# A change to a kernel

A Trainium2 kernel in Tile for eight cores. Each change is traced through the code before it is run; then its result is given, and at the end why.

## The inputs

From the reference program:

~~~python
D_MODEL = 1024
BATCH = 1
SEQ = 512
DEPTH = 2
N_MIXERS = 2
N_A = (DEPTH + 1) // 2
N_B = DEPTH // 2
D_FF = 2816
LRU_WIDTH = D_MODEL
LRU_HEADS = 16
LRU_HEAD_DIM = LRU_WIDTH // LRU_HEADS
LRU_C = 8.0
CONV_WIDTH = 4
SG_WIDTH = D_MODEL
SG_HEADS = 8
SG_HEAD_DIM = SG_WIDTH // SG_HEADS
CHUNK = 128
NORM_EPS = 1e-6
kernel_name = "hybrid_rglru_chunked_gmlp_macaron"
_drawn_inputs = setup_float32
def setup_float32(seed: int = 0) -> dict:
    key = jax.random.key(0)
    ks = jax.random.split(key, 32)
    f32 = jnp.float32
    def nrm(k, shape, fan_in):
        return jax.random.normal(k, shape, f32) * (fan_in ** -0.5)
    def gain(k, shape):
        return 1.0 + 0.05 * jax.random.normal(k, shape, f32)
    def small(k, shape):
        return 0.01 * jax.random.normal(k, shape, f32)
    x = jax.random.normal(ks[0], (BATCH, SEQ, D_MODEL), f32)
    a0 = jax.random.uniform(ks[14], (N_A, LRU_WIDTH), f32, 0.9, 0.999)
    p0 = a0 ** (1.0 / LRU_C)
    rec_lambda = jnp.log(p0) - jnp.log1p(-p0)
    return {
        "x": x,
        "ffn1_norm": gain(ks[1], (DEPTH, D_MODEL)),
        "ffn1_w_in": nrm(ks[2], (DEPTH, D_MODEL, 2 * D_FF), D_MODEL),
        "ffn1_w_out": nrm(ks[3], (DEPTH, D_FF, D_MODEL), D_FF),
        "mix_norm": gain(ks[4], (DEPTH, D_MODEL)),
        "ffn2_norm": gain(ks[5], (DEPTH, D_MODEL)),
        "ffn2_w_in": nrm(ks[6], (DEPTH, D_MODEL, 2 * D_FF), D_MODEL),
        "ffn2_w_out": nrm(ks[7], (DEPTH, D_FF, D_MODEL), D_FF),
        "rec_w_in": nrm(ks[8], (N_A, D_MODEL, 2 * LRU_WIDTH), D_MODEL),
        "rec_conv_w": nrm(ks[9], (N_A, CONV_WIDTH, LRU_WIDTH), CONV_WIDTH),
        "rec_conv_b": small(ks[10], (N_A, LRU_WIDTH)),
        "rec_gate_a_w": nrm(ks[11], (N_A, LRU_HEADS, LRU_HEAD_DIM, LRU_HEAD_DIM), LRU_HEAD_DIM),
        "rec_gate_a_b": small(ks[12], (N_A, LRU_HEADS, LRU_HEAD_DIM)),
        "rec_gate_x_w": nrm(ks[13], (N_A, LRU_HEADS, LRU_HEAD_DIM, LRU_HEAD_DIM), LRU_HEAD_DIM),
        "rec_gate_x_b": small(ks[15], (N_A, LRU_HEADS, LRU_HEAD_DIM)),
        "rec_lambda": rec_lambda,
        "rec_w_out": nrm(ks[16], (N_A, LRU_WIDTH, D_MODEL), LRU_WIDTH),
        "sg_w_in": nrm(ks[17], (N_B, D_MODEL, 2 * SG_WIDTH), D_MODEL),
        "sg_v_norm": gain(ks[18], (N_B, SG_WIDTH)),
        "sg_w_s": nrm(ks[19], (N_B, SG_HEADS, CHUNK, CHUNK), CHUNK),
        "sg_b_s": 1.0 + 0.1 * jax.random.normal(ks[20], (N_B, SG_HEADS, CHUNK), f32),
        "sg_w_out": nrm(ks[21], (N_B, SG_WIDTH, D_MODEL), SG_WIDTH),
        "final_norm": gain(ks[22], (D_MODEL,)),
    }
def setup_float32(seed=0):
    import zlib
    import numpy as np
    out = dict(_drawn_inputs(seed))
    spreads = {}
    factors = {'rec_gate_a_b': 48.25, 'rec_gate_x_b': 32.603, 'sg_v_norm': 3.62}
    for name, (base, spread) in spreads.items():
        noise = np.random.default_rng([zlib.crc32(name.encode()), seed]).standard_normal(out[name].shape)
        drawn = base * np.exp(spread * noise) if base else spread * noise
        out[name] = __import__('jax').numpy.asarray(drawn.astype(out[name].dtype))
    for name, factor in factors.items():
        out[name] = (out[name] * factor).astype(out[name].dtype)
    return out
def setup_inputs():
    return {k: jnp.asarray(v).astype(jnp.bfloat16) for k, v in setup_float32(0).items()}
~~~

## The kernel

This version passes the check below.

~~~python
from concourse import mybir
import concourse.bass as bass
from concourse.masks import make_identity
BF = mybir.dt.bfloat16
F32 = mybir.dt.float32
I32 = mybir.dt.int32
ALU = mybir.AluOpType
ACTF = mybir.ActivationFunctionType
AX = mybir.AxisListType
NCH = 4
T = 128
D = 1024
KT = 8
FF = 352
EPS = 1e-6
NS = 6
MAGIC = 1597463007.0
GROUP = [list(range(8))]
ALL = ("core_a", "core_b", "hbm")
def input_shard_spec():
    return {
        "ffn1_w_out": (None, ALL, None),
        "ffn2_w_out": (None, ALL, None),
        "rec_conv_w": (None, None, ALL),
        "rec_conv_b": (None, ALL),
        "rec_gate_a_w": (None, ALL, None, None),
        "rec_gate_a_b": (None, ALL, None),
        "rec_gate_x_w": (None, ALL, None, None),
        "rec_gate_x_b": (None, ALL, None),
        "rec_lambda": (None, ALL),
        "rec_w_out": (None, ALL, None),
        "sg_v_norm": (None, ALL),
        "sg_w_s": (None, ALL, None, None),
        "sg_b_s": (None, ALL, None),
        "sg_w_out": (None, ALL, None),
    }
class Buf:
    def __init__(self, pool, tag, shape, dt, bufs):
        self.pool, self.tag, self.shape, self.dt, self.bufs = pool, tag, shape, dt, bufs
        self.t = None
        self.users = 0
        self.taken = False
    def __getitem__(self, k):
        return self.t[k]
class Op:
    __slots__ = ("eng", "dur", "fn", "deps", "lat", "key", "bufs", "end", "n", "succ", "ready", "idx", "tail")
class Plan:
    SAME = {"PE": 0.0, "ACT": 0.13, "DVE": 0.13, "POOL": 0.06, "SP": 0.0}
    def __init__(self):
        self.ops = []
    def op(self, eng, dur, fn, deps=(), bufs=(), lat=0.0, c=0, bonus=0.0):
        o = Op()
        o.eng, o.dur, o.fn, o.lat = eng, dur, fn, lat
        o.deps = [d for d in deps if d is not None]
        o.bufs = list(bufs)
        for b in o.bufs:
            b.users += 1
        o.key = bonus - 5.0 * c
        o.end = None
        o.succ = []
        o.idx = len(self.ops)
        self.ops.append(o)
        return o
    def _delay(self, a, b):
        if a.eng == b.eng and a.lat == 0.0:
            return self.SAME[a.eng]
        return 0.2 + a.lat
    def run(self):
        for o in self.ops:
            o.n = len(o.deps)
            o.ready = 0.0
            for d in o.deps:
                d.succ.append(o)
        for o in reversed(self.ops):
            o.tail = o.dur + max([self._delay(o, s) + s.tail for s in o.succ], default=0.0)
        cand = [o for o in self.ops if o.n == 0]
        free = {e: 0.0 for e in self.SAME}
        slots = {}
        left = {}
        releases = []
        now = 0.0
        done = 0
        events = []
        while done < len(self.ops):
            for r in [r for r in releases if r[0] <= now + 1e-9]:
                slots[r[1]] -= 1
                releases.remove(r)
            progressed = True
            while progressed:
                progressed = False
                for e in free:
                    if free[e] > now + 1e-9:
                        continue
                    best = None
                    for o in cand:
                        if o.eng != e or o.ready > now + 1e-9:
                            continue
                        need = {}
                        for b in o.bufs:
                            if not b.taken:
                                need[b.tag] = need.get(b.tag, 0) + 1
                        lim = {b.tag: b.bufs for b in o.bufs}
                        if any(slots.get(t, 0) + k > lim[t] for t, k in need.items()):
                            continue
                        if best is None or o.tail + o.key > best.tail + best.key:
                            best = o
                    if best is None:
                        continue
                    o = best
                    cand.remove(o)
                    for b in o.bufs:
                        if not b.taken:
                            b.taken = True
                            slots[b.tag] = slots.get(b.tag, 0) + 1
                            b.t = b.pool.tile(b.shape, b.dt, name=b.tag, tag=b.tag, bufs=b.bufs)
                            left[id(b)] = b.users
                    o.fn()
                    o.end = now + o.dur
                    free[e] = o.end
                    for b in o.bufs:
                        left[id(b)] -= 1
                        if left[id(b)] == 0:
                            releases.append((o.end + 0.2, b.tag))
                            events.append(o.end + 0.2)
                    events.append(o.end)
                    for s in o.succ:
                        s.n -= 1
                        t = o.end + self._delay(o, s)
                        s.ready = max(s.ready, t)
                        if s.n == 0:
                            cand.append(s)
                            events.append(s.ready)
                    done += 1
                    progressed = True
            later = [t for t in events if t > now + 1e-9]
            if not later:
                assert done == len(self.ops), "schedule stuck"
                break
            now = min(later)
            events = later
        return max(o.end + o.lat for o in self.ops)
def kernel(tc, ins, outs):
    nc = tc.nc
    out = outs[0]
    pid = nc.sync.partition_id()
    pid_act = nc.scalar.partition_id()
    with (
        tc.sbuf_pool(name="wt", bufs=1) as wp,
        tc.sbuf_pool(name="wk", bufs=1) as wk,
        tc.psum_pool(name="ps", bufs=1) as pp,
        tc.manual_schedule(),
    ):
        build(tc, nc, ins, out, pid, pid_act, wp, wk, pp)
def build(tc, nc, ins, out, pid, pid_act, wp, wk, pp):
    act_, dve, pe, pool, sp = nc.scalar, nc.vector, nc.tensor, nc.gpsimd, nc.sync
    x0 = wp.tile([128, D], BF, name="x0")
    hn0 = wp.tile([128, KT, T], BF, name="hn0")
    n1 = wp.tile([16, 128], BF, name="n1")
    prA = wp.tile([24, 128], BF, name="prA")
    prB = wp.tile([24, 128], BF, name="prB")
    xown = wp.tile([64, D], BF, name="xown")
    warm = wp.tile([128, 512], BF, name="warm")
    dummy = wp.tile([128, 1], F32, name="dummy")
    dve.memset(warm[:], 0.0)
    dve.memset(dummy[:], 0.0)
    sp.dma_start(out=x0[:], in_=ins["x"][0, 0:T, :])
    act_.dma_start(out=n1[:], in_=ins["ffn1_norm"].rearrange("l (k p) -> (l k) p", p=128))
    for c in range(NCH):
        act_.dma_start(out=xown[c * 16:(c + 1) * 16, :], in_=ins["x"][0, bass.ds(pid_act * 16 + c * T, 16), :])
    act_.activation(dummy[:], dummy[:], ACTF.Silu)
    win, wout, mwin, mwout = {}, {}, {}, {}
    for key in ("f10", "f20", "f11", "f21"):
        win[key] = wp.tile([128, KT, 2, 384], BF, name=f"wi_{key}")
        wout[key] = wp.tile([128, 3, D], BF, name=f"wo_{key}")
    for key in ("rec", "sg"):
        mwin[key] = wp.tile([128, KT, 2, 128], BF, name=f"mwi_{key}")
        mwout[key] = wp.tile([128, D], BF, name=f"mwo_{key}")
    ident = wp.tile([128, 128], BF, name="ident")
    make_identity(nc, ident[:])
    for key in ("f10", "f20", "f11", "f21"):
        dve.memset(win[key][:, :, :, FF:384], 0.0)
    paced = []
    def load(out, in_, pace=True):
        d = sp.dma_start(out=out, in_=in_)
        if pace:
            if len(paced) >= 2:
                tc.add_manual_dep(d.ins, paced[-2].ins.name, mybir.DependencyInfo(
                    mybir.DependencyClass.Sync, mybir.DependencyReason.DATA), reason="pace")
            paced.append(d)
    def load_in(key, wi, l, gu, hh, pace=True):
        src = wi[l].rearrange("(k p) f -> p k f", p=128)
        load(win[key][:, hh * 4:(hh + 1) * 4, gu, 0:FF],
             src[:, hh * 4:(hh + 1) * 4, bass.ds(pid * FF + gu * 2816, FF)], pace)
    def load_out(key, wo, l, pace=True):
        load(wout[key][:, 0:2, :], wo[l, 0:256, :].rearrange("(k p) d -> p k d", p=128), pace)
        load(wout[key][0:96, 2, :], wo[l, 256:352, :], pace)
    def load_mix(key, wi, wo):
        src = wi[0].rearrange("(k p) f -> p k f", p=128)
        for gu in range(2):
            load(mwin[key][:, :, gu, :], src[:, :, bass.ds(pid * 128 + gu * 1024, 128)])
        load(mwout[key][:], wo[0])
    def load_ffn(key, wi, wo, l, pace=True):
        for gu in range(2):
            for hh in range(2):
                load_in(key, wi, l, gu, hh, pace)
        load_out(key, wo, l, pace)
    w1i, w1o, w2i, w2o = ins["ffn1_w_in"], ins["ffn1_w_out"], ins["ffn2_w_in"], ins["ffn2_w_out"]
    load_ffn("f10", w1i, w1o, 0, False)
    load_mix("rec", ins["rec_w_in"], ins["rec_w_out"])
    load(prB[0:16, :], ins["ffn2_norm"].rearrange("l (k p) -> (l k) p", p=128))
    load(prB[16:24, :], ins["final_norm"].rearrange("(k p) -> k p", p=128))
    load_ffn("f20", w2i, w2o, 0)
    load_ffn("f11", w1i, w1o, 1)
    load_mix("sg", ins["sg_w_in"], ins["sg_w_out"])
    wsraw = wp.tile([128, 128], BF, name="wsraw")
    bs = wp.tile([1, 128], BF, name="bs")
    gv = wp.tile([128, 128], BF, name="gv")
    load(wsraw[:], ins["sg_w_s"][0, 0])
    load(bs[:], ins["sg_b_s"][0])
    load(gv[:], ins["sg_v_norm"][0:1, :].broadcast_to([128, 128]))
    load_ffn("f21", w2i, w2o, 1)
    ones = wp.tile([128, 128], BF, name="ones")
    dve.memset(ones[:], 1.0 / D)
    epst = wp.tile([128, 16], BF, name="epst")
    dve.memset(epst[:], 0.0)
    hi = 1.02519989013671875e-3
    dve.memset(epst[0:1, :], hi)
    dve.memset(epst[32:33, :], EPS * D - hi)
    gw = wp.tile([128, 256], BF, name="gw")
    dve.memset(gw[:], 0.0)
    one1 = wp.tile([1, 128], BF, name="one1")
    dve.memset(one1[:], 1.0)
    rbuf = wp.tile([128, 3 + NCH * T], BF, name="rbuf")
    dve.memset(rbuf[:, 0:3], 0.0)
    hscan = [wp.tile([128, T], F32, name=f"hs{c}") for c in range(NCH)]
    hown = [wp.tile([128, KT, 16], F32, name=f"h{c}") for c in range(NCH)]
    n1t = wp.tile([128, 16], F32, name="n1t")
    pta = wp.tile([128, 24], F32, name="pta")
    ptb = wp.tile([128, 24], F32, name="ptb")
    sp2 = wp.tile([128, 1], F32, name="sp2")
    hb = wp.tile([128, 2], F32, name="hb")
    gvh = wp.tile([128, 128], F32, name="gvh")
    wsm = wp.tile([128, 128], BF, name="wsm")
    wsT = wp.tile([128, 128], BF, name="wsT")
    cdiag = wp.tile([128, 4, 128], BF, name="cdiag")
    adst = [[wp.tile([128, 8, 128], BF, name=f"ad{s}_{c}") for c in range(NCH)] for s in range(2)]
    gdst = [[wp.tile([128, 8, 128], BF, name=f"gd{s}_{c}") for c in range(NCH)] for s in range(2)]
    odst = [gdst[(NS - 1) % 2][c][:].rearrange("p r f -> p (r f)") for c in range(NCH)]
    sdst = [wp.tile([128, 8], F32, name=f"sd_{c}") for c in range(NCH)]
    def ad(s, c):
        return adst[s % 2][c]
    def gd(s, c):
        return gdst[s % 2][c]
    shared = [t[:] for ts in adst + gdst + [sdst] for t in ts]
    with tc.collective(replica_groups=GROUP, shared_outs=shared, sems=2 * NS * NCH + 2 * NCH) as cc:
        sems = list(cc.sems)
        NROW = {"ffn1_norm": (n1t, 0), "ffn2_norm": (ptb, 0), "final_norm": (ptb, 16)}
        row = 0
        for nm, src in (
            ("mix_norm", ins["mix_norm"].rearrange("l (k p) -> (l k) p", p=128)),
            ("conv_w", ins["rec_conv_w"][0]),
            ("conv_b", ins["rec_conv_b"][:, :]),
            ("lam", ins["rec_lambda"][:, :]),
            ("ba", ins["rec_gate_a_b"].rearrange("o h d -> o (h d)")),
            ("bx", ins["rec_gate_x_b"].rearrange("o h d -> o (h d)")),
        ):
            n = src.shape[0]
            pool.dma_start(out=prA[row:row + n, :], in_=src)
            NROW[nm] = (pta, row)
            row += n
        gwr = wp.tile([128, 2, 64], BF, name="gwr")
        for i, nm in enumerate(("rec_gate_a_w", "rec_gate_x_w")):
            pool.dma_start(out=gwr[:, i, :], in_=ins[nm][0].rearrange("h i j -> (h i) j"))
        P = Plan()
        def B(tag, shape, dt=F32, bufs=2):
            return Buf(wk, tag, shape, dt, bufs)
        def PB(tag, shape, dt=F32, bufs=2):
            return Buf(pp, tag, shape, dt, bufs)
        def col(nm, i=0):
            t, r = NROW[nm]
            return t[:, r + i:r + i + 1]
        def cols8(nm, l=0):
            t, r = NROW[nm]
            return t[:, r + 8 * l:r + 8 * l + 8]
        def send(src_ap, dst_ap, **kw):
            sem = sems.pop()
            inc = cc.remote_dma_broadcast_einops(dst_ap, src_ap, remote_sem=sem, **kw)
            cc.wait_inc(sem, inc, acquire=[dst_ap])
        def rsqrt(v, dep, p, n, c, bonus, vbufs):
            cost = 0.065 + n / 960.0
            y = B("rsy0" + str(n), [p, n], I32, 3)
            o = P.op("DVE", cost, lambda: dve.tensor_scalar(y[:], v().bitcast(I32), -0.5, MAGIC, ALU.mult, ALU.add),
                     [dep], [y] + vbufs, c=c, bonus=bonus)
            yap = lambda y=y: y[:].bitcast(F32)
            yb = y
            for it in range(2):
                t, t2, yn = (B(f"rs{q}{it}_{n}", [p, n], F32, 3) for q in "abc")
                o = P.op("DVE", cost, lambda t=t, yap=yap: dve.tensor_tensor(t[:], yap(), yap(), ALU.mult),
                         [o], [t, yb], c=c, bonus=bonus)
                o = P.op("DVE", cost, lambda t=t, t2=t2: dve.scalar_tensor_tensor(t2[:], t[:], -0.5, v(), ALU.mult, ALU.mult),
                         [o], [t, t2] + vbufs, c=c, bonus=bonus)
                o = P.op("DVE", cost, lambda t2=t2, yn=yn, yap=yap: dve.scalar_tensor_tensor(
                    yn[:], t2[:], 1.5, yap(), ALU.add, ALU.mult), [o], [t2, yn, yb], c=c, bonus=bonus)
                yb = yn
                yap = lambda yn=yn: yn[:]
            return yb, o
        wm = PB("y", [128, 512])
        P.op("PE", 3.5, lambda: [pe.matmul(wm[:], warm[:, 0:128], warm[:], start=True, stop=True) for _ in range(8)], [], [wm], bonus=1000)
        np1 = PB("m", [128, 16], BF)
        o = P.op("PE", 0.1, lambda: pe.transpose(np1[:], n1[:], ident[0:16, 0:16]), [], [np1], bonus=900)
        ops_n1 = P.op("DVE", 0.1, lambda: dve.tensor_copy(n1t[:], np1[:]), [o], [np1], bonus=900)
        def load_op(t):
            return P.op("SP", 0.0, lambda: None, [], lat=t, bonus=1000)
        ld = load_op(3.2)
        junk = B("junk0", [128, D], BF, 1)
        ss, v = B("ss0", [128, 1], F32, 1), B("v0", [128, 1], F32, 1)
        dg = B("dg", [128, 128], BF, 1)
        bn = 50
        o = P.op("ACT", 0.95, lambda: act_.activation(
            junk[:], x0[:], ACTF.Square, scale=1.0 / 32.0, accum_out=ss[:]), [ld], [junk, ss], bonus=bn)
        o = P.op("DVE", 0.07, lambda: dve.tensor_scalar(v[:], ss[:], EPS, None, ALU.add), [o], [ss, v], bonus=bn)
        rs, o = rsqrt(lambda: v[:], o, 128, 1, 0, bn, [v])
        o = P.op("DVE", 0.2, lambda: dve.tensor_scalar(dg[:], ident[:], rs[:], None, ALU.mult), [o], [dg, rs], bonus=bn)
        hn_ready = []
        for half in range(2):
            xp = PB("y", [128, 4, 128])
            def mm(xp=xp, half=half):
                for k in range(4):
                    kk = half * 4 + k
                    pe.matmul(xp[:, k, :], x0[:, kk * 128:(kk + 1) * 128], dg[:], start=True, stop=True)
            om = P.op("PE", 0.3, mm, [o], [xp, dg], bonus=bn)
            if half == 0:
                oe = P.op("DVE", 0.6, lambda xp=xp: dve.tensor_tensor(
                    hn0[:, 0:4, :], xp[:], n1t[:, 0:4].unsqueeze(2).broadcast_to([128, 4, 128]), ALU.mult),
                    [om, ops_n1], [xp], bonus=bn)
            else:
                def ev(xp=xp):
                    for k in range(4):
                        act_.activation(hn0[:, 4 + k, :], xp[:, k, :], ACTF.Copy, scale=n1t[:, 4 + k:5 + k])
                oe = P.op("ACT", 0.65, ev, [om, ops_n1], [xp], bonus=bn)
            hn_ready.append(oe)
        ld = load_op(4.2)
        xo = PB("m", [128, KT, 64], BF)
        def xot():
            for k in range(KT):
                pe.transpose(xo[:, k, :], xown[:, k * 128:(k + 1) * 128], ident[0:64, 0:64])
        o = P.op("PE", 0.5, xot, [ld], [xo], bonus=30)
        res_ready = [
            P.op("DVE", 0.2, lambda c=c: dve.tensor_copy(hown[c][:], xo[:, :, c * 16:(c + 1) * 16]), [o], [xo], bonus=30, c=(c - 1) % 4)
            for c in range(NCH)
        ]
        def params(raw, dst, n, t):
            prp = PB("m", [128, 24], BF)
            o = P.op("PE", 0.1, lambda: pe.transpose(prp[:, 0:n], raw[0:n, :], ident[0:n, 0:n]), [load_op(t)], [prp], bonus=10)
            return P.op("DVE", 0.12, lambda: dve.tensor_copy(dst[:, 0:n], prp[:, 0:n]), [o], [prp], bonus=10)
        p_ready = params(prA, pta, row, 9.0)
        pB_ready = params(prB, ptb, 24, 18.0)
        def rec_params():
            act_.activation(sp2[:], col("lam"), ACTF.Softplus, scale=-1.0)
            act_.activation(dummy[:], dummy[:], ACTF.Silu)
        osp = P.op("ACT", 2.8, rec_params, [p_ready])
        def rec_params2():
            dve.tensor_scalar(sp2[:], sp2[:], 2.0, None, ALU.mult)
            dve.tensor_scalar(hb[:, 0:1], col("ba"), 0.5, None, ALU.mult)
            dve.tensor_scalar(hb[:, 1:2], col("bx"), 0.5, None, ALU.mult)
            for i in range(2):
                for h in range(2):
                    dve.tensor_copy(gw[h * 64:(h + 1) * 64, i * 128 + h * 64:i * 128 + (h + 1) * 64],
                                    gwr[h * 64:(h + 1) * 64, i, :])
            for j in range(4):
                dve.tensor_scalar(cdiag[:, j, :], ident[:], col("conv_w", j), None, ALU.mult)
        rec_ready = P.op("DVE", 1.5, rec_params2, [osp])
        ld = load_op(43.0)
        o = P.op("POOL", 0.4, lambda: pool.affine_select(
            out=wsm[:], in_=wsraw[:], pattern=[[-1, 128]], compare_op=ALU.is_ge, fill=0.0, base=0, channel_multiplier=1), [ld])
        wsp = PB("m", [128, 128], BF)
        o = P.op("PE", 0.1, lambda: pe.transpose(wsp[:], wsm[:], ident[:]), [o], [wsp])
        def sgp():
            dve.tensor_copy(wsT[:], wsp[:])
            dve.tensor_scalar(gvh[:], gv[:], 0.5, None, ALU.mult)
        sg_ready = P.op("DVE", 0.4, sgp, [o], [wsp])
        def rhs(s, c, k):
            if s == 0 and c == 0:
                return hn0[:, k, :]
            return gd(s - 1, c)[:].rearrange("p r (k t) -> p k r t", k=KT)[:, k]
        def out_proj(s, c, dep, a, acts, w, nk, scale):
            ysend = B("ysend", [128, 8, 128], BF, 3)
            evs = []
            for half in range(2):
                y = PB("y", [128, 4, 128])
                def mm(half=half, y=y):
                    for m in range(4):
                        mo = (half * 4 + m) * 128
                        for k in range(nk):
                            r = 96 if k == 2 else 128
                            lhsT = w[0:r, k, mo:mo + 128] if nk > 1 else w[:, mo:mo + 128]
                            pe.matmul(y[:, m, :], lhsT, acts(k)[0:r], start=(k == 0), stop=(k == nk - 1))
                o = P.op("PE", 4 * nk * 0.067, mm, [dep], [y, a], c=c)
                def ev(half=half, y=y):
                    yv = ysend[:].rearrange("p s (m t) -> p m s t", m=KT)
                    act_.activation(yv[:, half * 4:(half + 1) * 4], y[:].rearrange("p m (s t) -> p m s t", s=8),
                                    ACTF.Copy, scale=scale)
                evs.append(P.op("ACT", 0.48, ev, [o], [y, ysend], c=c, bonus=2))
            return P.op("POOL", 0.1, lambda: send(ysend[:], ad(s, c)[:], rearrange="R p S f -> S p R f"),
                        evs, [ysend], lat=1.5, c=c, bonus=20)
        def in_proj(s, c, deps, w, gu, m, ps, sl):
            def mm():
                for k in range(KT):
                    pe.matmul(sl(ps), w[:, k, gu, m * 128:(m + 1) * 128], rhs(s, c, k), start=(k == 0), stop=(k == KT - 1))
            return P.op("PE", KT * 0.067, mm, deps, [ps], c=c)
        def ffn(s, c, key, scale, deps):
            w = win[key]
            g = PB("g", [128, 3, 128])
            u = PB("u", [128, 3, 128])
            og = [in_proj(s, c, deps, w, 0, m, g, lambda ps, m=m: ps[:, m, :]) for m in range(3)]
            ou = [in_proj(s, c, deps + og, w, 1, m, u, lambda ps, m=m: ps[:, m, :]) for m in range(3)]
            sg = B("sgt", [128, 3, 128], F32, 2)
            a = B("act", [128, 3, 128], BF, 2)
            o = P.op("ACT", 0.4, lambda: act_.activation(sg[:], g[:], ACTF.Silu), og, [g, sg], c=c)
            o = P.op("DVE", 0.47, lambda: dve.tensor_tensor(a[:], sg[:], u[:], ALU.mult), [o] + ou, [sg, u, a], c=c, bonus=2)
            return out_proj(s, c, o, a, lambda k: a[:, k, :], wout[key], 3, scale)
        def gelu2(ps, sl, dep, nm, odt, c):
            x2, z, z2, th = (B(nm + q, [128, T]) for q in ("x2", "z", "z2", "th"))
            g2 = B(nm + "g2", [128, T], odt)
            o = P.op("ACT", 0.16, lambda: act_.activation(x2[:], sl(ps), ACTF.Square), [dep], [ps, x2], c=c)
            o = P.op("ACT", 0.2, lambda: act_.activation(z[:], x2[:], ACTF.Copy, scale=0.044715, bias=1.0), [o], [x2, z], c=c)
            o = P.op("DVE", 0.2, lambda: dve.tensor_tensor(z2[:], z[:], sl(ps), ALU.mult), [o], [z, z2, ps], c=c)
            o = P.op("ACT", 0.2, lambda: act_.activation(th[:], z2[:], ACTF.Tanh, scale=0.7978845608028654), [o], [z2, th], c=c)
            o = P.op("DVE", 0.2, lambda: dve.scalar_tensor_tensor(g2[:], th[:], 1.0, sl(ps), ALU.add, ALU.mult), [o], [th, ps, g2], c=c)
            return g2, o
        scan_dep = [None]
        def rec(s, c, deps):
            w = mwin["rec"]
            ps = PB("g", [128, 2, 128])
            opr = in_proj(s, c, deps, w, 1, 0, ps, lambda p: p[:, 1, :])
            opy = in_proj(s, c, deps + [opr], w, 0, 0, ps, lambda p: p[:, 0, :])
            off = 3 + c * T
            o = P.op("ACT", 0.16, lambda: act_.activation(rbuf[:, off:off + T], ps[:, 1, :], ACTF.Copy), [opr], [ps], c=c)
            gp = PB("u", [128, 3, 128])
            def conv():
                for j in range(4):
                    b = off - 3 + j
                    pe.matmul(gp[:, 2, :], cdiag[:, j, :], rbuf[:, b:b + T], start=(j == 0), stop=(j == 3))
            o = P.op("PE", 0.27, conv, [o, rec_ready], [gp], c=c, bonus=5)
            rcb = B("rcb", [128, T], BF)
            orc = P.op("ACT", 0.16, lambda: act_.activation(rcb[:], gp[:, 2, :], ACTF.Identity, bias=col("conv_b")), [o], [gp, rcb], c=c)
            def gates():
                for i in range(2):
                    pe.matmul(gp[:, i, :], gw[:, i * 128:(i + 1) * 128], rcb[:], start=True, stop=True)
            ogt = P.op("PE", 0.14, gates, [orc], [gp, rcb], c=c, bonus=5)
            ta, tx, tp, tpc, r1a, r1, av, y0, tx1, m1 = (B(q, [128, T]) for q in ("ta", "tx", "tp", "tpc", "r1a", "r1", "av", "qy0", "tx1", "m1"))
            o = P.op("ACT", 0.16, lambda: act_.activation(ta[:], gp[:, 0, :], ACTF.Tanh, bias=hb[:, 0:1], scale=0.5), [ogt], [gp, ta], c=c, bonus=2)
            otp = P.op("ACT", 0.2, lambda: act_.activation(tp[:], ta[:], ACTF.Tanh, bias=sp2[:], scale=sp2[:]), [o], [ta, tp], c=c, bonus=2)
            otx = P.op("ACT", 0.16, lambda: act_.activation(tx[:], gp[:, 1, :], ACTF.Tanh, bias=hb[:, 1:2], scale=0.5), [ogt], [gp, tx], c=c)
            o = P.op("POOL", 0.27, lambda: pool.tensor_scalar(tx1[:], tx[:], 1.0, None, ALU.add), [otx], [tx, tx1], c=c)
            om1 = P.op("POOL", 0.4, lambda: pool.tensor_tensor(m1[:], tx1[:], rcb[:], ALU.mult), [o], [tx1, m1, rcb], c=c)
            otc = P.op("DVE", 0.14, lambda: dve.tensor_scalar(tpc[:], tp[:], 0.0, None, ALU.max), [otp], [tp, tpc], c=c)
            o = P.op("DVE", 0.14, lambda: dve.tensor_scalar(r1a[:], tpc[:], 1.0, None, ALU.add), [otc], [tpc, r1a], c=c)
            or1 = P.op("DVE", 0.2, lambda: dve.reciprocal(r1[:], r1a[:]), [o], [r1a, r1], c=c)
            oav = P.op("POOL", 0.27, lambda: pool.tensor_scalar(av[:], r1[:], 2.0, -1.0, ALU.mult, ALU.add), [or1], [r1, av], c=c)
            om2 = P.op("DVE", 0.2, lambda: dve.tensor_tensor(m1[:], m1[:], r1[:], ALU.mult), [or1, om1], [r1, m1], c=c)
            y, oy = rsqrt(lambda: tpc[:], otc, 128, T, c, 0, [tpc])
            w1 = B("w1", [128, T])
            bx = B("bx", [128, T])
            o = P.op("DVE", 0.2, lambda: dve.tensor_tensor(w1[:], tpc[:], y[:], ALU.mult), [oy], [tpc, y, w1], c=c)
            o = P.op("DVE", 0.2, lambda: dve.tensor_tensor(bx[:], m1[:], w1[:], ALU.mult), [o, om2], [m1, w1, bx], c=c)
            osc = P.op("DVE", 0.3, lambda: dve.tensor_tensor_scan(
                hscan[c][:], av[:], bx[:], 0.0 if c == 0 else hscan[c - 1][:, T - 1:T], ALU.mult, ALU.add),
                [o, oav, scan_dep[0]], [av, bx], c=c)
            scan_dep[0] = osc
            g2, og = gelu2(ps, lambda p: p[:, 0, :], opy, "ry", F32, c)
            a = B("ract", [128, T], BF)
            o = P.op("DVE", 0.2, lambda: dve.scalar_tensor_tensor(a[:], g2[:], 0.5, hscan[c][:], ALU.mult, ALU.mult), [osc, og], [g2, a], c=c)
            return out_proj(s, c, o, a, lambda k: a[:], mwout["rec"], 1, 1.0)
        def sgm(s, c, deps):
            w = mwin["sg"]
            ps = PB("g", [128, 2, 128])
            opv = in_proj(s, c, deps, w, 1, 0, ps, lambda p: p[:, 1, :])
            opu = in_proj(s, c, deps + [opv], w, 0, 0, ps, lambda p: p[:, 0, :])
            vt, ov = gelu2(ps, lambda p: p[:, 1, :], opv, "sv", BF, c)
            v2 = PB("u", [128, 128], BF)
            ot = P.op("PE", 0.1, lambda: pe.transpose(v2[:], vt[:], ident[:]), [ov], [vt, v2], c=c, bonus=5)
            junk, st, ms = B("sjunk", [128, T]), B("st", [128, 1]), B("sms", [128, 1])
            o = P.op("ACT", 0.2, lambda: act_.activation(junk[:], v2[:], ACTF.Square, scale=0.5 / 32.0, accum_out=st[:]), [ot], [v2, junk, st], c=c)
            o = P.op("POOL", 0.1, lambda: send(st[:], sdst[c][:], repeat="R p f -> S p (R f)"), [o], [st], lat=1.3, c=c, bonus=20)
            u2, ou = gelu2(ps, lambda p: p[:, 0, :], opu, "ry", F32, c)
            o = P.op("DVE", 0.1, lambda: dve.tensor_reduce(ms[:], sdst[c][:], AX.X, ALU.add), [o], [ms], c=c)
            ms2 = B("sms2", [128, 1])
            o = P.op("DVE", 0.07, lambda: dve.tensor_scalar(ms2[:], ms[:], EPS, None, ALU.add), [o], [ms, ms2], c=c)
            rstd, o = rsqrt(lambda: ms2[:], o, 128, 1, c, 0, [ms2])
            vn = B("svn", [128, T], BF)
            o = P.op("DVE", 0.2, lambda: dve.scalar_tensor_tensor(vn[:], v2[:], rstd[:], gvh[:], ALU.mult, ALU.mult), [o, sg_ready], [v2, rstd, vn], c=c)
            sps = PB("m", [128, 128])
            def spat():
                pe.matmul(sps[:], one1[:], bs[:], start=True, stop=False)
                pe.matmul(sps[:], vn[:], wsT[:], start=False, stop=True)
            o = P.op("PE", 0.15, spat, [o], [sps, vn], c=c, bonus=5)
            a = B("ract", [128, T], BF)
            o = P.op("DVE", 0.2, lambda: dve.scalar_tensor_tensor(a[:], u2[:], 0.5, sps[:], ALU.mult, ALU.mult), [o, ou], [u2, sps, a], c=c)
            return out_proj(s, c, o, a, lambda k: a[:], mwout["sg"], 1, 1.0)
        def owner(s, c, gname, gl, dep):
            bn = 8
            d = ad(s, c)
            t1, t2, t3 = B("t1", [128, 4, 128], BF), B("t2", [128, 2, 128]), B("t3", [128, 128])
            h = hown[c]
            o = P.op("DVE", 0.335, lambda: dve.tensor_tensor(t1[:], d[:, 0:4], d[:, 4:8], ALU.add), [dep], [t1], c=c, bonus=bn)
            o = P.op("DVE", 0.335, lambda: dve.tensor_tensor(t2[:], t1[:, 0:2], t1[:, 2:4], ALU.add), [o], [t1, t2], c=c, bonus=bn)
            o = P.op("DVE", 0.2, lambda: dve.tensor_tensor(t3[:], t2[:, 0], t2[:, 1], ALU.add), [o], [t2, t3], c=c, bonus=bn)
            hf = h[:].rearrange("p k t -> p (k t)")
            oh = P.op("DVE", 0.2, lambda: dve.tensor_tensor(hf, hf, t3[:], ALU.add), [o, res_ready[c]], [t3], c=c, bonus=bn)
            return norm(s, c, gname, gl, oh)
        def norm(s, c, gname, gl, oh):
            bn = 8
            h = hown[c]
            sq = B("hsq", [128, KT, 16], BF)
            osq = P.op("ACT", 0.2, lambda: act_.activation(sq[:], h[:], ACTF.Square), [oh], [sq], c=c, bonus=bn)
            last = s == NS - 1
            hg = B("hgl" if last else "hg", [128, KT, 16], BF if last else F32)
            gready = {"ffn1_norm": ops_n1, "mix_norm": p_ready}.get(gname, pB_ready)
            ohg = P.op("POOL", 0.41, lambda: pool.tensor_tensor(
                hg[:], h[:], cols8(gname, gl).unsqueeze(2).broadcast_to([128, KT, 16]), ALU.mult), [oh, gready], [hg], c=c, bonus=bn)
            if last:
                return final(c, sq, osq, hg, ohg)
            nps = PB("m", [128, 16])
            def nmm():
                pe.matmul(nps[:], ones[:], epst[:], start=True, stop=False)
                for k in range(KT):
                    pe.matmul(nps[:], ones[:], sq[:, k, :], start=False, stop=(k == KT - 1))
            o = P.op("PE", 0.3, nmm, [osq], [nps, sq], c=c, bonus=bn + 10)
            rstd, o = rsqrt(lambda: nps[:], o, 128, 16, c, bn, [nps])
            hn = B("hnsend", [128, KT, 16], BF, 3)
            o = P.op("DVE", 0.2, lambda: dve.tensor_tensor(
                hn[:], hg[:], rstd[:].unsqueeze(1).broadcast_to([128, KT, 16]), ALU.mult), [o, ohg], [hn, hg, rstd], c=c, bonus=bn)
            return P.op("POOL", 0.1, lambda: send(hn[:].rearrange("p k t -> p (k t)"), gd(s, c)[:], repeat="R p f -> S p R f"),
                        [o], [hn], lat=1.5, c=c, bonus=20)
        def final(c, sq, osq, hg, ohg):
            bn = 8
            nps = PB("m", [16, 1])
            def nmm():
                pe.matmul(nps[:], epst[:], ones[:, 0:1], start=True, stop=False)
                for k in range(KT):
                    pe.matmul(nps[:], sq[:, k, :], ones[:, 0:1], start=False, stop=(k == KT - 1))
            o = P.op("PE", 0.3, nmm, [osq], [nps, sq], c=c, bonus=bn + 10)
            rstd, o = rsqrt(lambda: nps[:], o, 16, 1, c, bn, [nps])
            op = PB("m", [16, D], BF)
            def tr():
                for k in range(KT):
                    pe.transpose(op[:, k * 128:(k + 1) * 128], hg[:, k, :], ident[:])
            ot = P.op("PE", 0.55, tr, [ohg], [op, hg], c=c, bonus=bn + 10)
            ob = B("ob", [16, D], BF)
            oa = P.op("DVE", 0.55, lambda: dve.tensor_scalar(ob[:, 0:512], op[:, 0:512], rstd[:], None, ALU.mult), [o, ot], [op, ob, rstd], c=c, bonus=bn)
            oc = P.op("ACT", 0.5, lambda: act_.activation(ob[:, 512:D], op[:, 512:D], ACTF.Copy, scale=rstd[:]), [o, ot], [op, ob, rstd], c=c, bonus=bn)
            o = P.op("POOL", 0.1, lambda: send(ob[:], odst[c], repeat="R t d -> S (R t) d"), [oa, oc], [ob], lat=1.5, c=c, bonus=20)
            return P.op("SP", 0.5, lambda: sp.dma_start(out=out[0, c * T:(c + 1) * T, :], in_=odst[c]), [o], lat=2.0, c=c)
        wload = {"f10": 7.0, "rec": 16.0, "f20": 26.0, "f11": 36.0, "sg": 42.0, "f21": 55.0}
        wl = {k: load_op(v) for k, v in wload.items()}
        for c in range(NCH):
            o = hn_ready if c == 0 else [norm(-1, c, "ffn1_norm", 0, res_ready[c])]
            o = ffn(0, c, "f10", 0.5, o + [wl["f10"]])
            o = owner(0, c, "mix_norm", 0, o)
            o = rec(1, c, [o, wl["rec"]])
            o = owner(1, c, "ffn2_norm", 0, o)
            o = ffn(2, c, "f20", 0.5, [o, wl["f20"]])
            o = owner(2, c, "ffn1_norm", 1, o)
            o = ffn(3, c, "f11", 0.5, [o, wl["f11"]])
            o = owner(3, c, "mix_norm", 1, o)
            o = sgm(4, c, [o, wl["sg"]])
            o = owner(4, c, "ffn2_norm", 1, o)
            o = ffn(5, c, "f21", 0.5, [o, wl["f21"]])
            owner(5, c, "final_norm", 0, o)
        P.run()
~~~

## The check

Each version is built for the chip and then run in the instruction-level simulator with its race detector on. The run must end, and the outputs must be finite and agree with the reference within bounds. A version can fail by a data race, a semaphore race, a deadlock, NaN or inf, wrong values, a read of memory that it has not written, or a refusal by the build. The simulator fills memory that was never written with NaN and refuses most reads of bytes that still belong to an earlier tile. Tile gives a tile its slot at its first write; tiles of one tag take their slots in the order in which the code first writes them, while other ready work may be reordered; a deadlock over slots is found when the kernel is built. The race detector takes semaphore waits and drains, with what follows from them, as order. Queue order serves between TensorE's matmuls and transposes, except in the row-tile case below; on another engine it does not order a compute instruction's write after an earlier compute instruction's read, whatever the distance. It also counts as data races, when nothing orders them, two engines on one PSUM bank and 32-partition quadrant, reads included; two matmuls from different row tiles of one tiling mode into one bank and quadrant; and two Pool instructions in which different Q7 cores both read or both write the same 16 partitions, the cores being counted from each operand's start partition. A wait on an engine's compute instruction covers its earlier compute instructions. Most reads of SBUF or PSUM bytes last written under another tensor's name are refused, padding included.

## Change 1, to the kernel above

~~~diff
--- before.py
+++ after.py
@@ -14,7 +14,8 @@
 FF = 352
 EPS = 1e-6
 NS = 6
-MAGIC = 1597463007.0
+MAGIC = 1597063007.0
+RA, RB, RC = -3.1477206393832047, 4.454175598622117, 0.4335691566076589
 GROUP = [list(range(8))]
 ALL = ("core_a", "core_b", "hbm")
 def input_shard_spec():
@@ -291,24 +292,19 @@
             y = B("rsy0" + str(n), [p, n], I32, 3)
             o = P.op("DVE", cost, lambda: dve.tensor_scalar(y[:], v().bitcast(I32), -0.5, MAGIC, ALU.mult, ALU.add),
                      [dep], [y] + vbufs, c=c, bonus=bonus)
-            yap = lambda y=y: y[:].bitcast(F32)
-            yb = y
-            for it in range(2):
-                t, t2, yn = (B(f"rs{q}{it}_{n}", [p, n], F32, 3) for q in "abc")
-                o = P.op("DVE", cost, lambda t=t, yap=yap: dve.tensor_tensor(t[:], yap(), yap(), ALU.mult),
-                         [o], [t, yb], c=c, bonus=bonus)
-                o = P.op("DVE", cost, lambda t=t, t2=t2: dve.scalar_tensor_tensor(t2[:], t[:], -0.5, v(), ALU.mult, ALU.mult),
-                         [o], [t, t2] + vbufs, c=c, bonus=bonus)
-                o = P.op("DVE", cost, lambda t2=t2, yn=yn, yap=yap: dve.scalar_tensor_tensor(
-                    yn[:], t2[:], 1.5, yap(), ALU.add, ALU.mult), [o], [t2, yn, yb], c=c, bonus=bonus)
-                yb = yn
-                yap = lambda yn=yn: yn[:]
-            return yb, o
+            yap = lambda: y[:].bitcast(F32)
+            t, z, w, r = (B(f"rs{q}_{n}", [p, n], F32, 3) for q in "tzwr")
+            kw = dict(c=c, bonus=bonus)
+            o = P.op("DVE", cost, lambda: dve.tensor_tensor(t[:], yap(), yap(), ALU.mult), [o], [t, y], **kw)
+            o = P.op("DVE", cost, lambda: dve.tensor_tensor(z[:], t[:], v(), ALU.mult), [o], [t, z] + vbufs, **kw)
+            o = P.op("DVE", cost, lambda: dve.scalar_tensor_tensor(w[:], z[:], RA, z[:], ALU.add, ALU.mult), [o], [z, w], **kw)
+            o = P.op("DVE", cost, lambda: dve.scalar_tensor_tensor(r[:], w[:], RB, yap(), ALU.add, ALU.mult), [o], [w, r, y], **kw)
+            return r, o
         wm = PB("y", [128, 512])
         P.op("PE", 3.5, lambda: [pe.matmul(wm[:], warm[:, 0:128], warm[:], start=True, stop=True) for _ in range(8)], [], [wm], bonus=1000)
         np1 = PB("m", [128, 16], BF)
         o = P.op("PE", 0.1, lambda: pe.transpose(np1[:], n1[:], ident[0:16, 0:16]), [], [np1], bonus=900)
-        ops_n1 = P.op("DVE", 0.1, lambda: dve.tensor_copy(n1t[:], np1[:]), [o], [np1], bonus=900)
+        ops_n1 = P.op("DVE", 0.1, lambda: dve.tensor_scalar(n1t[:], np1[:], RC, None, ALU.mult), [o], [np1], bonus=900)
         def load_op(t):
             return P.op("SP", 0.0, lambda: None, [], lat=t, bonus=1000)
         ld = load_op(3.2)
@@ -349,12 +345,16 @@
             P.op("DVE", 0.2, lambda c=c: dve.tensor_copy(hown[c][:], xo[:, :, c * 16:(c + 1) * 16]), [o], [xo], bonus=30, c=(c - 1) % 4)
             for c in range(NCH)
         ]
-        def params(raw, dst, n, t):
+        def params(raw, dst, n, t, ng):
+            def cp():
+                dve.tensor_scalar(dst[:, 0:ng], prp[:, 0:ng], RC, None, ALU.mult)
+                if n > ng:
+                    dve.tensor_copy(dst[:, ng:n], prp[:, ng:n])
             prp = PB("m", [128, 24], BF)
             o = P.op("PE", 0.1, lambda: pe.transpose(prp[:, 0:n], raw[0:n, :], ident[0:n, 0:n]), [load_op(t)], [prp], bonus=10)
-            return P.op("DVE", 0.12, lambda: dve.tensor_copy(dst[:, 0:n], prp[:, 0:n]), [o], [prp], bonus=10)
-        p_ready = params(prA, pta, row, 9.0)
-        pB_ready = params(prB, ptb, 24, 18.0)
+            return P.op("DVE", 0.2, cp, [o], [prp], bonus=10)
+        p_ready = params(prA, pta, row, 9.0, 16)
+        pB_ready = params(prB, ptb, 24, 18.0, 24)
         def rec_params():
             act_.activation(sp2[:], col("lam"), ACTF.Softplus, scale=-1.0)
             act_.activation(dummy[:], dummy[:], ACTF.Silu)
@@ -377,7 +377,7 @@
         o = P.op("PE", 0.1, lambda: pe.transpose(wsp[:], wsm[:], ident[:]), [o], [wsp])
         def sgp():
             dve.tensor_copy(wsT[:], wsp[:])
-            dve.tensor_scalar(gvh[:], gv[:], 0.5, None, ALU.mult)
+            dve.tensor_scalar(gvh[:], gv[:], 0.5 * RC, None, ALU.mult)
         sg_ready = P.op("DVE", 0.4, sgp, [o], [wsp])
         def rhs(s, c, k):
             if s == 0 and c == 0:
@@ -428,6 +428,16 @@
             o = P.op("ACT", 0.2, lambda: act_.activation(th[:], z2[:], ACTF.Tanh, scale=0.7978845608028654), [o], [z2, th], c=c)
             o = P.op("DVE", 0.2, lambda: dve.scalar_tensor_tensor(g2[:], th[:], 1.0, sl(ps), ALU.add, ALU.mult), [o], [th, ps, g2], c=c)
             return g2, o
+        def gelu2_pool(ps, sl, dep, nm, c):
+            xs, x2, z, z2, th, th1, g2 = (B(nm + q, [128, T]) for q in ("xs", "x2", "z", "z2", "th", "th1", "g2"))
+            o0 = P.op("ACT", 0.16, lambda: act_.activation(xs[:], sl(ps), ACTF.Copy), [dep], [ps, xs], c=c)
+            o = P.op("ACT", 0.2, lambda: act_.activation(x2[:], xs[:], ACTF.Square), [o0], [xs, x2], c=c)
+            o = P.op("ACT", 0.2, lambda: act_.activation(z[:], x2[:], ACTF.Copy, scale=0.044715, bias=1.0), [o], [x2, z], c=c)
+            o = P.op("POOL", 0.38, lambda: pool.tensor_tensor(z2[:], z[:], xs[:], ALU.mult), [o], [z, z2, xs], c=c)
+            o = P.op("ACT", 0.2, lambda: act_.activation(th[:], z2[:], ACTF.Tanh, scale=0.7978845608028654), [o], [z2, th], c=c)
+            o = P.op("POOL", 0.27, lambda: pool.tensor_scalar(th1[:], th[:], 1.0, None, ALU.add), [o], [th, th1], c=c)
+            o = P.op("POOL", 0.38, lambda: pool.tensor_tensor(g2[:], th1[:], xs[:], ALU.mult), [o], [th1, xs, g2], c=c)
+            return g2, o
         scan_dep = [None]
         def rec(s, c, deps):
             w = mwin["rec"]
@@ -455,20 +465,31 @@
             o = P.op("POOL", 0.27, lambda: pool.tensor_scalar(tx1[:], tx[:], 1.0, None, ALU.add), [otx], [tx, tx1], c=c)
             om1 = P.op("POOL", 0.4, lambda: pool.tensor_tensor(m1[:], tx1[:], rcb[:], ALU.mult), [o], [tx1, m1, rcb], c=c)
             otc = P.op("DVE", 0.14, lambda: dve.tensor_scalar(tpc[:], tp[:], 0.0, None, ALU.max), [otp], [tp, tpc], c=c)
-            o = P.op("DVE", 0.14, lambda: dve.tensor_scalar(r1a[:], tpc[:], 1.0, None, ALU.add), [otc], [tpc, r1a], c=c)
-            or1 = P.op("DVE", 0.2, lambda: dve.reciprocal(r1[:], r1a[:]), [o], [r1a, r1], c=c)
+            kw = dict(c=c, bonus=1)
+            o = P.op("POOL", 0.27, lambda: pool.tensor_scalar(r1a[:], tpc[:], 1.0, None, ALU.add), [otc], [tpc, r1a], **kw)
+            rv = B("rv0", [128, T])
+            o = P.op("POOL", 0.27, lambda rv=rv: pool.tensor_scalar(rv[:], tpc[:], -0.470588, 0.941176, ALU.mult, ALU.add), [otc], [tpc, rv], **kw)
+            for it in range(2):
+                e, f = B(f"re{it}", [128, T]), B(f"rf{it}", [128, T])
+                nx = r1 if it else B("rv1", [128, T])
+                o = P.op("POOL", 0.38, lambda e=e, rv=rv: pool.tensor_tensor(e[:], r1a[:], rv[:], ALU.mult), [o], [r1a, rv, e], **kw)
+                o = P.op("POOL", 0.27, lambda e=e, f=f, q=(1.0, 1.00173)[1 - it]: pool.tensor_scalar(f[:], e[:], -q, 2.0 * q, ALU.mult, ALU.add), [o], [e, f], **kw)
+                o = P.op("POOL", 0.38, lambda f=f, rv=rv, nx=nx: pool.tensor_tensor(nx[:], rv[:], f[:], ALU.mult), [o], [f, rv, nx], **kw)
+                rv = nx
+            or1 = o
             oav = P.op("POOL", 0.27, lambda: pool.tensor_scalar(av[:], r1[:], 2.0, -1.0, ALU.mult, ALU.add), [or1], [r1, av], c=c)
-            om2 = P.op("DVE", 0.2, lambda: dve.tensor_tensor(m1[:], m1[:], r1[:], ALU.mult), [or1, om1], [r1, m1], c=c)
+            m2 = B("m2", [128, T])
+            om2 = P.op("POOL", 0.38, lambda: pool.tensor_tensor(m2[:], m1[:], r1[:], ALU.mult), [or1, om1], [r1, m1, m2], c=c, bonus=1)
             y, oy = rsqrt(lambda: tpc[:], otc, 128, T, c, 0, [tpc])
             w1 = B("w1", [128, T])
             bx = B("bx", [128, T])
-            o = P.op("DVE", 0.2, lambda: dve.tensor_tensor(w1[:], tpc[:], y[:], ALU.mult), [oy], [tpc, y, w1], c=c)
-            o = P.op("DVE", 0.2, lambda: dve.tensor_tensor(bx[:], m1[:], w1[:], ALU.mult), [o, om2], [m1, w1, bx], c=c)
+            o = P.op("DVE", 0.2, lambda: dve.scalar_tensor_tensor(w1[:], tpc[:], RC, y[:], ALU.mult, ALU.mult), [oy], [tpc, y, w1], c=c)
+            o = P.op("DVE", 0.2, lambda: dve.tensor_tensor(bx[:], m2[:], w1[:], ALU.mult), [o, om2], [m2, w1, bx], c=c)
             osc = P.op("DVE", 0.3, lambda: dve.tensor_tensor_scan(
                 hscan[c][:], av[:], bx[:], 0.0 if c == 0 else hscan[c - 1][:, T - 1:T], ALU.mult, ALU.add),
                 [o, oav, scan_dep[0]], [av, bx], c=c)
             scan_dep[0] = osc
-            g2, og = gelu2(ps, lambda p: p[:, 0, :], opy, "ry", F32, c)
+            g2, og = gelu2_pool(ps, lambda p: p[:, 0, :], opy, "ry", c)
             a = B("ract", [128, T], BF)
             o = P.op("DVE", 0.2, lambda: dve.scalar_tensor_tensor(a[:], g2[:], 0.5, hscan[c][:], ALU.mult, ALU.mult), [osc, og], [g2, a], c=c)
             return out_proj(s, c, o, a, lambda k: a[:], mwout["rec"], 1, 1.0)
@@ -483,7 +504,7 @@
             junk, st, ms = B("sjunk", [128, T]), B("st", [128, 1]), B("sms", [128, 1])
             o = P.op("ACT", 0.2, lambda: act_.activation(junk[:], v2[:], ACTF.Square, scale=0.5 / 32.0, accum_out=st[:]), [ot], [v2, junk, st], c=c)
             o = P.op("POOL", 0.1, lambda: send(st[:], sdst[c][:], repeat="R p f -> S p (R f)"), [o], [st], lat=1.3, c=c, bonus=20)
-            u2, ou = gelu2(ps, lambda p: p[:, 0, :], opu, "ry", F32, c)
+            u2, ou = gelu2_pool(ps, lambda p: p[:, 0, :], opu, "ry", c)
             o = P.op("DVE", 0.1, lambda: dve.tensor_reduce(ms[:], sdst[c][:], AX.X, ALU.add), [o], [ms], c=c)
             ms2 = B("sms2", [128, 1])
             o = P.op("DVE", 0.07, lambda: dve.tensor_scalar(ms2[:], ms[:], EPS, None, ALU.add), [o], [ms, ms2], c=c)
~~~

### Trace

1. Hunks in order.
   - `MAGIC` lowered by 400000; constants `RA, RB, RC` added.
   - `rsqrt`: two Newton rounds become one quadratic; tags `rst_`, `rsz_`, `rsw_`, `rsr_` (3 slots each) replace six; the result lacks the factor RC.
   - `n1t` is scaled by RC.
   - `params` scales its first `ng` columns by RC (16 of 24 in `pta`, 24 of 24 in `ptb`).
   - `gvh` is scaled by `0.5 * RC`.
   - New `gelu2_pool`: one PSUM copy to `xs`, then ACT and Pool ops; new tags `ryxs`, `ryth1`.
   - `rec`: reciprocal moves from DVE to a Pool chain on `r1a`, `rv0`, `re*`, `rf*`, `rv1`, `r1`; `m2` replaces the in-place `m1`; `w1` takes RC; the gelu moves to Pool.
   - `sgm`: `u2` uses `gelu2_pool`.

2. Is the quadratic a reciprocal root? With z = v·y², the claim is RC·√z·(z²+RA·z+RB) ≈ 1. At z=1: 1−3.14772+4.45418=2.30646, times 0.433569 gives 1.00001. At z=0.9: 2.43123·0.433569·0.948683=1.00002. At z=0.846: about 0.9997. At z=1.02 it stays within 1e-4. The lowered MAGIC cuts y by 2.4 to 4.8 percent from the classic ±3.4 percent guess, so z lies in about 0.84 to 1.02. Accurate to about 3e-4.

3. Can v=0 overflow, since `tpc` is clamped at 0? y is then about 1.3e19, y² about 1.6e38, below the fp32 limit; z=0, w=0, r=RB·y about 6e19, and `w1` = 0·RC·r = 0. Finite.

4. Does every user restore RC exactly once? `dg` feeds `hn0`, which multiplies by `n1t`. `norm` and `final` multiply by `cols8` of `n1t`, `pta` columns 0 to 15 or `ptb` 0 to 23. `mix_norm` is the first source, n=16, so `ng=16` stops just before `conv_w`; `row` ends at 16+4+1+1+1+1=24. `sgm` uses `gvh`, and `rec` has RC in `w1`. Each path has it once.

5. Reciprocal values. r1a = 1+t in [1,2]; rv0·r1a runs from 0.941 to 1.059. The first round uses q=1.00173 (`[1 - it]` with it=0), leaving ±0.0017; the second uses q=1.0, leaving 3e-6. `r1` comes from `nx = r1 if it`, so `oav` and `om2` read the last round. Arithmetic is sound.

6. Space and legality. The persistent pool comes to about 136.7 KB and the work pool to about 67.2 KB after nine new 1 KiB tags less two 1.5 KiB ones and four smaller ones: about 204.0 KB against about 213 KB, a margin above 5 KiB. New Pool operands are `xs`, `z`, `th`, `rv`, all SBUF at partition 0, so each Q7 core keeps its own partitions. No Pool op names `ps`; the Trainium skill's PSUM page bars GpSimd from PSUM, and the ACT copy into `xs` keeps that.

7. Does each read in the new Pool chain have its writer planned before it? The lines:
   - `o = P.op("POOL", 0.27, ... r1a[:], tpc[:] ..., [otc], [tpc, r1a], **kw)`
   - `o = P.op("POOL", 0.27, ... rv[:], tpc[:] ..., [otc], [tpc, rv], **kw)`
   - `o = P.op("POOL", 0.38, ... e[:], r1a[:], rv[:] ..., [o], [r1a, rv, e], **kw)`

   The second assignment overwrites `o`. The `e` op therefore depends only on the `rv` writer. No later op names the `r1a` writer in `deps`. The old code did chain it: `or1` had `[o]` from the `r1a` op.

8. Does the planner keep source order anyway? `run` picks the ready candidate with the largest `tail + key`. The `r1a` writer has no successors, so its `tail` is its own 0.27. The `rv` writer's tail covers the rest of the chunk's kernel, tens of microseconds. Both have the same `key` and become ready at the same moment, `otc` end + 0.2. So `rv` always goes first.

9. After `rv` ends at time E, `e` is ready at E+0.06 (`SAME["POOL"]`). At E, the `r1a` writer is a candidate, with about the smallest tail on the queue. It runs before `e` only if no other Pool op is ready at E. Any other Pool op takes at least 0.1, past E+0.06, and then `e` outranks the `r1a` writer. The shared tag does not block `e`: `if not b.taken` lets `e` itself take `r1a`'s slot, creating the tile and reading it unwritten.

10. Is Pool busy then? Trace chunk 0 without outside contention, from the end O of `opr`. `opy` ends O+0.536; `xs` runs on ACT 0.736–0.896; `x2` 1.026–1.226; `rcb` 1.226–1.386; `z` 1.386–1.586; gates 1.586–1.726; `z2` on Pool 1.786–2.166. `ta` 1.926–2.086, `tx` 2.086–2.246, `tp` 2.246–2.446, `th` 2.446–2.646. `tx1` on Pool 2.446–2.716; `om1` 2.776–3.176; `otc` 2.646–2.786, so `rv` and `r1a` are ready at 2.986.

11. At 3.176 `rv` wins and ends at 3.446. `th1` has been ready since 2.846 and beats the `r1a` writer: 3.446–3.716. At 3.716 `e` (ready 3.506) beats the `r1a` writer again. `e` is emitted first, reading `r1a` before anything wrote it.

12. Could contention rescue it? PE work of chunks 1 to 3 can delay the gates while `th1` and `g2` finish earlier; then Pool may be idle at E and `r1a` slips into the gap. That has to happen for all four chunks, while sends, `hg` ops and gelu ops of other chunks also use Pool. The exact schedule is not computed here; it is fixed, not random.

13. What does an early read meet? The tile is new by `b.pool.tile(...)` and has no write, hence no slot and no contents under its name. Tile derives dependencies from accesses in emitted order, so the later write cannot supply the value. That is a read of unwritten memory; NaN would only follow from it.

14. Remaining places. `m2` is a fresh tile with `m1` read after `om1`; `gelu2_pool` links each op to its predecessor, and `xs` has four users, so it stays held until `g2`. `prp` in `cp` is bound before `run` calls it. The loop lambdas bind `rv, e, f, nx` as defaults. These close.

15. Weighing. The arithmetic, scaling and space hold. The one fault is the lost dependency on the `r1a` writer, with a priority rule that actively pushes it last; the uncontended trace reaches the bad order in chunk 0. The forecast is a read of a never-written tile, with a remaining chance that idle gaps on Pool hide it in every chunk.

Verdict before the run: it reads memory that it has not written, or goes out of bounds (chance of passing: 24 in 100).

### Result

The version read memory that it had not written, or went out of bounds.

~~~text
concourse.bass_interp.WorkerFailure: Worker process crashed during simulation: 1 (exit code 1), 2 (exit code 1), 3 (exit code 1), 4 (exit code 1), 5 (exit code 1), 6 (exit code 1), 7 (exit code 1)
Worker 1 raised RuntimeError: Attempt to read data for sbuf tensor r1a_939 (id: 172) accessed memory that's uninitialized
(The other workers' errors are in this exception's `raised`, and on stderr.)
~~~

## Trying a fix

Steps 7 to 9 and 13 found this fault: the `r1a_939` that worker 1 reads uninitialized is the tile of tag `r1a`, read by the first `e` op, whose only dependency is the `rv0` writer. The repair must make that op wait for both writers.

~~~diff
--- before.py
+++ after.py
@@ -467,5 +467,5 @@
             otc = P.op("DVE", 0.14, lambda: dve.tensor_scalar(tpc[:], tp[:], 0.0, None, ALU.max), [otp], [tp, tpc], c=c)
             kw = dict(c=c, bonus=1)
-            o = P.op("POOL", 0.27, lambda: pool.tensor_scalar(r1a[:], tpc[:], 1.0, None, ALU.add), [otc], [tpc, r1a], **kw)
+            ora = P.op("POOL", 0.27, lambda: pool.tensor_scalar(r1a[:], tpc[:], 1.0, None, ALU.add), [otc], [tpc, r1a], **kw)
             rv = B("rv0", [128, T])
             o = P.op("POOL", 0.27, lambda rv=rv: pool.tensor_scalar(rv[:], tpc[:], -0.470588, 0.941176, ALU.mult, ALU.add), [otc], [tpc, rv], **kw)
@@ -473,5 +473,5 @@
                 e, f = B(f"re{it}", [128, T]), B(f"rf{it}", [128, T])
                 nx = r1 if it else B("rv1", [128, T])
-                o = P.op("POOL", 0.38, lambda e=e, rv=rv: pool.tensor_tensor(e[:], r1a[:], rv[:], ALU.mult), [o], [r1a, rv, e], **kw)
+                o = P.op("POOL", 0.38, lambda e=e, rv=rv: pool.tensor_tensor(e[:], r1a[:], rv[:], ALU.mult), [o, ora], [r1a, rv, e], **kw)
                 o = P.op("POOL", 0.27, lambda e=e, f=f, q=(1.0, 1.00173)[1 - it]: pool.tensor_scalar(f[:], e[:], -q, 2.0 * q, ALU.mult, ALU.add), [o], [e, f], **kw)
                 o = P.op("POOL", 0.38, lambda f=f, rv=rv, nx=nx: pool.tensor_tensor(nx[:], rv[:], f[:], ALU.mult), [o], [f, rv, nx], **kw)
~~~

With `ora` in its dependencies, each `e` op is planned only after the `r1a` writer, so the tile is written before any read. No tile or byte is added. The remaining risks are a planner stall over the two-slot tags, a slot deadlock at build time from the new emission order, and values outside the bounds, which the early stop hid. The constants check out by hand, so a pass is likelier. Chance of passing: 82 in 100.

The patched version passed the check.

The run confirms that the patch cures the fault: both `e` products now wait for `ora`. The result also shows no planner stall, slot deadlock or value out of bounds, though the version was not run on a chip. Only the first product needed `ora`; the second already follows it through `f` and `nx`, so nothing is given up there. The Pool chain stays whole.

## Why change 1 failed

The rule comes from the planner's code: the only order that it promises between two ops is what `deps` lists, directly or through a chain. A shared `Buf` in `bufs` counts users and slots but orders nothing. Before the change, the DVE reciprocal listed the writer of `r1a`, which protected the read.

A chip would be harmed (not run): the emitted program itself multiplies before `r1a` is computed, so stale bytes enter `r1`, `av` and `m2`.

The trace in hindsight. The trace's forecast was right. Steps 7 to 9 decided it, by the overwritten `o` and the order in which the planner picks. The timing in steps 10 and 11 recounts correctly from the planned durations and delays.

Step 2 is false in "z lies in about 0.84 to 1.02": with the lowered `MAGIC`, z runs from about 0.885 to 1.005, so the fit errs by a few 1e-5, not "about 3e-4". Its product at z=0.9 comes to 1.00001, not 1.00002.

Step 6's list of new Pool operands is incomplete: `z2`, `th1`, `g2`, `tpc`, `r1a`, `e`, `f` and `m2` belong on it too. They also lie in SBUF from partition 0, so the step's conclusion stands.

Step 8 is false in "So `rv` always goes first", and step 9 in "only if no other Pool op is ready at E": the planner also skips an op whose tag is full, `slots.get(t, 0) + k > lim[t]`, so full `rv0` slots could let the `r1a` writer go ahead.

The result settles step 12's doubt: idle Pool gaps did not hide the fault everywhere. The pass of the patched version bears out step 15 that the arithmetic, scaling and space hold.

To carry over. When a chain in a hand-written planner gains a second producer, check that each consumer's `deps` reaches the writer of every buffer it reads; reusing one variable for both producers silently drops the first.
